# A change to a kernel

A Trainium2 kernel in raw Bass. Each change is traced through the code before it is run; then its result is given, and at the end why.

## The inputs

From the reference program:

~~~python
D_MODEL = 1024
BATCH = 1
SEQ = 256
DEPTH = 2
ATT_HEADS = 4
D_ATT = D_MODEL // 2
ATT_DV = D_ATT // ATT_HEADS
ATT_DK = ATT_DV // 2
CC_CH = D_MODEL // 4
CC_GROUPS = 4
CC_K = 31
SC_CH = D_MODEL // 4
SC_K = 3
D_MIX = D_ATT + CC_CH + SC_CH
Q_COLS = ATT_HEADS * 2 * ATT_DK
K_COLS = ATT_HEADS * 2 * ATT_DK
V_COLS = ATT_HEADS * ATT_DV
CC_COLS = 2 * CC_CH
SC_COLS = 3 * SC_CH
D_IN = Q_COLS + K_COLS + V_COLS + CC_COLS + SC_COLS
D_FF = ((8 * D_MODEL // 3 + 255) // 256) * 256
MEM_LEN = 256
XA_HEADS = 4
XA_HD = D_MODEL // XA_HEADS
Q_BLOCK = 128
EPS = 1e-6
kernel_name = "hymba_style_diffattn_conformer_shortconv_hybrid"
_drawn_inputs = setup_inputs
def setup_inputs(seed: int = 0) -> dict:
    key = jax.random.key(seed)
    ks = iter(jax.random.split(key, 40))
    def nrm(shape, scale):
        return jax.random.normal(next(ks), shape, jnp.float32) * scale
    def gain(shape):
        return 1.0 + nrm(shape, 0.02)
    L, D, F = DEPTH, D_MODEL, D_FF
    return {
        "x": nrm((BATCH, SEQ, D), 1.0),
        "mem": nrm((BATCH, MEM_LEN, D), 1.0),
        "ffn1_norm": gain((L, D)),
        "ffn1_w_gate": nrm((L, D, F), D ** -0.5),
        "ffn1_w_up": nrm((L, D, F), D ** -0.5),
        "ffn1_w_down": nrm((L, F, D), F ** -0.5),
        "mix_norm": gain((L, D)),
        "w_in": nrm((L, D, D_IN), D ** -0.5),
        "lam_q1": nrm((L, ATT_DK), 0.1),
        "lam_k1": nrm((L, ATT_DK), 0.1),
        "lam_q2": nrm((L, ATT_DK), 0.1),
        "lam_k2": nrm((L, ATT_DK), 0.1),
        "diff_subln": gain((L, ATT_DV)),
        "cc_dw": nrm((L, CC_K, CC_CH), CC_K ** -0.5),
        "cc_dw_b": nrm((L, CC_CH), 0.01),
        "cc_ln_g": gain((L, CC_CH)),
        "cc_ln_b": nrm((L, CC_CH), 0.01),
        "sc_dw": nrm((L, SC_K, SC_CH), SC_K ** -0.5),
        "w_out": nrm((L, D_MIX, D), D_MIX ** -0.5),
        "xa_norm": gain((L, D)),
        "mem_norm": gain((L, D)),
        "xa_wq": nrm((L, D, XA_HEADS * XA_HD), D ** -0.5),
        "xa_wkv": nrm((L, D, 2 * XA_HEADS * XA_HD), D ** -0.5),
        "xa_wo": nrm((L, XA_HEADS * XA_HD, D), D ** -0.5),
        "ffn2_norm": gain((L, D)),
        "ffn2_w_gate": nrm((L, D, F), D ** -0.5),
        "ffn2_w_up": nrm((L, D, F), D ** -0.5),
        "ffn2_w_down": nrm((L, F, D), F ** -0.5),
        "final_norm": gain((D,)),
    }
def setup_inputs(seed=0):
    import zlib
    import numpy as np
    out = dict(_drawn_inputs(seed))
    spreads = {}
    factors = {'ffn1_norm': 3.739,
     'lam_q1': 3.103,
     'lam_k2': 2.801,
     'diff_subln': 4.854,
     'cc_dw_b': 7.347,
     'cc_ln_g': 6.607,
     'cc_ln_b': 8.0,
     'xa_norm': 8.0,
     'mem_norm': 8.0,
     'ffn2_norm': 6.05,
     'final_norm': 2.745}
    for name, (base, spread) in spreads.items():
        noise = np.random.default_rng([zlib.crc32(name.encode()), seed]).standard_normal(out[name].shape)
        drawn = base * np.exp(spread * noise) if base else spread * noise
        out[name] = __import__('jax').numpy.asarray(drawn.astype(out[name].dtype))
    for name, factor in factors.items():
        out[name] = (out[name] * factor).astype(out[name].dtype)
    return out
~~~

## The kernel

This version passes the check below. Parts that the changes do not touch are left out, as marked.

~~~python
from contextlib import ExitStack
import concourse.bass as bass
from concourse import mybir
F32 = mybir.dt.float32
F32R = mybir.dt.float32r
BF16 = mybir.dt.bfloat16
ALU = mybir.AluOpType
ACT = mybir.ActivationFunctionType
AX_X = mybir.AxisListType.X
P = 128
EPS = 1e-6
NORMS = ("ffn1_norm", "mix_norm", "xa_norm", "ffn2_norm", "mem_norm")
D, T, L, F = 1024, 256, 2, 2816
# ... lines 14 to 16 left out
KD = D // P
TT = T // P
N = 512
CF = P
STEPS = F // CF
LAST = STEPS - 1
# ... lines 23 to 25 left out
SLOTS_H = 4
# ... lines 27 to 29 left out
FFN_BLOCKS = 3 * STEPS
MIDDLE = 11 + 8 + 4 + 4 + 4
NB = 2 * FFN_BLOCKS + MIDDLE
# ... lines 33 to 37 left out
        stage = f"ffn{f + 1}"
        for ks in head_parts(4 * l + 3 * f):
# ... lines 40 to 50 left out
    for stage, n in (("in", NIN), ("kv", NKV), ("out", NOUT), ("q", NQ), ("o", NO)):
# ... lines 52 to 55 left out
INDEX = {name: i for i, (name, width) in enumerate(RING_BLOCKS)}
def ring_places():
    place, before, at = [], [], 0
    for i, (_, w) in enumerate(RING_BLOCKS):
        at = 0 if at + w > RING else at
# ... lines 61 to 79 left out
K_ID = 0
K_MEAN = K_ID + P
K_DIST = K_MEAN + P
NCONST = K_DIST + TT * T
MASKED = 1e38
class Signals:
    def __init__(self, sem, events):
        self.sem, self.order, self.n, self.next = sem, {e: i for i, e in enumerate(events)}, len(events), 0
# ... lines 88 to 94 left out
def hymba_kernel(nc, x_d, mem_d, memT_d, w_d, par_d, const_d, fin_d, out_d):
    ctx = ExitStack()
    with ctx:
        def sb(name, shape, dt=F32):
            return ctx.enter_context(nc.sbuf_tensor(name, shape, dt))
        def sem(name):
            return ctx.enter_context(nc.semaphore(name))
# ... lines 102 to 106 left out
        x = sb("x", [P, TT, D])
        a = sb("a", [P, KD, 2, T], F32R)
        a_hi, a_lo = a[:, :, 0, :], a[:, :, 1, :]
        m_hi = sb("m_hi", [P, KD, T], F32R)
        m_lo = sb("m_lo", [P, KD, T], F32R)
        hT_hi = sb("hT_hi", [P, SLOTS_H, T], F32R)
        hT_lo = sb("hT_lo", [P, SLOTS_H, T], F32R)
        const = sb("const", [P, NCONST])
        ident = const[:, K_ID:K_ID + P]
# ... lines 116 to 121 stand in the diff
        var = sb("var", [P, TT])
        rinv = sb("rinv", [P, TT])
        ssm = sb("ssm", [P, TT])
        rmem = sb("rmem", [P, TT])
        junk = sb("junk", [P, D], BF16)
        zqk = sb("zqk", [P, 2, TT, N])
# ... lines 128 to 135 left out
        diag = scratch[:, 6 * T:7 * T]
        rinv_bc = scratch[:, 7 * T:8 * T]
        v_sb = sb("v_sb", [P, TT, N])
        u_sb = sb("u_sb", [P, TT, CC])
        gbc = sb("gbc", [P, TT, N])
# ... lines 141 to 146 left out
        acc = sb("acc", [P, 2, T])
# ... lines 148 to 155 left out
        kx = sb("kx", [P, TT, D])
        m_raw = kx[:, :, :].rearrange("p t n -> p (t n)").rearrange("p (k m) -> p k m", k=KD)
        vx = sb("vx", [P, TT, D])
        kxT = sb("kxT", [P, KD, T])
# ... lines 160 to 172 left out
        fing = gbc[:, :, :].rearrange("p t n -> p (t n)")
        y = vx
        GG = ctx.enter_context(nc.psum_tensor("G", [P, 4, N], F32))
        G = [GG[:, i, :] for i in range(4)]
        DB = [ctx.enter_context(nc.psum_tensor(f"D{i}", [P, N], F32)) for i in range(4)]
# ... lines 178 to 184 stand in the diff
        s_par = sem("params_loaded")
        s_mraw = sem("memT_loaded")
        s_out = sem("out_stored")
        w_in = [sem(f"w_loaded{i}") for i in range(LOADS)]
# ... lines 189 to 192 left out
        s_zero = sem("zeros_set")
# ... lines 194 to 201 left out
        s_rinv = sem("rinv_ready")
        s_diag = sem("diag_ready")
        s_bc = sem("rinv_in_psum")
        s_rbc = sem("rinv_broadcast")
        s_tail = sem("tail_copied")
        s_sum = sem("gate_up_summed")
        s_gu = sem("gate_up_scaled")
        s_silu = sem("silu_ready")
# ... lines 210 to 217 stand in the diff
        conv_act = signals("conv_act", ["sig", "uT", "gbc", "sT", "gbT", "std", "schi", "cchi"])
        conv_dve = signals("conv_dve", ["u", "gch", "acc", "sq", "sclo", "norm", "cclo"])
        conv_pool = signals("conv_pool", ["sc"])
        units = range(TT * HEADS)
# ... lines 222 to 239 left out
        for s_, first in ((xa_pe, "S2"), (xa_act, "pT1")):
# ... lines 241 to 243 left out
            s_.order = {e: i for i, e in enumerate(order)}
        XA_SPLITS = {4: (("o", 1), ("o", 2)), 6: (("o", 3),), 8: (("ffn2", ("gu", 0, 0, 4)),)}
# ... lines 246 to 249 left out
        def part(i):
            return slice(PLACE[i], PLACE[i] + RING_BLOCKS[i][1])
        def heads(l, stage):
            return [i for i, ((bl, bs, n), _) in enumerate(RING_BLOCKS)
                    if (bl, bs) == (l, stage) and (n in (0, 1, 2, 3) if stage in ("in", "q") else n[0] == "gu" and n[1] < 2)]
        def after_ffn(l, f):
            return heads(l, "in") if f == 0 else heads(l + 1, "ffn1") if l + 1 < L else []
# ... lines 257 to 265 stand in the diff
        def chunk(l, f, c):
            return 2 * STEPS * l + STEPS * f + c + 1
        def gain(norm, k):
            c = C_GAIN + 8 * NORMS.index(norm) + k
# ... lines 270 to 272 left out
        def tok(t):
            return slice(t * P, (t + 1) * P)
        def xT(k):
            bank, c = (G[2], DB[0], DB[2])[k // 2 if k < 4 else 2], (k - 4) // 2 if k > 5 else 0
            if k % 2:
                bank = (G[3], DB[1], DB[3])[k // 2 if k < 4 else 2]
            return bank[:, c * T:(c + 1) * T]
        def kv_banks(ch):
            return G[0:2] if ch % 2 == 0 else DB[2:4]
        block = ctx.enter_context(nc.Block())
        @block.sync
        def _(sp):
            def source(i):
# ... lines 286 to 291 left out
                base = l * NB + (0 if stage == "ffn1" else FFN_BLOCKS + MIDDLE)
# ... lines 293 to 303 left out
            def load(i):
                if BEFORE[i]:
                    sp.wait_ge(s_lo, BEFORE[i])
                src = source(i)
                n = src.shape[1]
                sp.dma_start(w_raw[:, part(i)].rearrange("p (a n) -> p a n", a=n), src).then_inc(w_in[i % LOADS], 16)
            def load_par(l):
                if l:
                    sp.wait_ge(s_alo, 32 * l)
                    sp.dma_start(par[:, 0:C_SUB], par_d[l:l + 1].rearrange("a p n -> (a p) n")[:, 0:C_SUB]
                                 ).then_inc(s_gain, 16)
                sp.dma_start(par[:, C_SUB:], par_d[l:l + 1].rearrange("a p n -> (a p) n")[:, C_SUB:]
                             ).then_inc(s_par, 16)
            for i, ((l, stage, n), _) in enumerate(RING_BLOCKS):
                load(i)
                if i in (1, 3, 5):
                    q = (i + 1) // 2
                    sp.dma_start(x[:, :, 2 * P * q:2 * P * (q + 1)],
                                 x_d[:, 2 * P * q:2 * P * (q + 1)].rearrange("(t p) n -> p t n", p=P)
                                 ).then_inc(s_x[q], 16)
                if i == 7:
                    sp.dma_start(const[:, K_MEAN:K_DIST], const_d[:, K_MEAN:K_DIST]).then_inc(s_mean, 16)
                if (l, stage, n) == (0, "ffn1", ("down", 0)):
                    load_par(0)
                if (stage, n) == ("ffn1", ("down", 4)):
                    sp.dma_start(m_raw, memT_d).then_inc(s_mraw, 16)
                if (stage, n) == ("ffn1", ("down", 5)):
                    sp.dma_start(vx[:, :, :], mem_d.rearrange("(t p) n -> p t n", p=P)).then_inc(s_mem, 16)
# ... lines 332 to 342 stand in the diff
            def rsqrt(out, mean_sq, v, n):
# ... lines 344 to 350 stand in the diff
            nc.gpsimd.memset(s_pad[:, :, :], 0.0)
            nc.gpsimd.memset(eps[:, :], EPS).then_inc(s_init, 1)
            pool.wait_ge(s_x[3], 16)
            pool.dma_start(const[:, K_DIST:], const_d[:, K_DIST:]).then_inc(s_const, 16)
            pool.drain()
            def norm(l, phase):
                pool.wait_ge(s_ssq, l * 4 + phase + 1)
                nc.gpsimd.tensor_tensor(var[:, :], ssq[:, 0, :], ssq[:, 1, :], ALU.add)
                pool.drain()
                rsqrt(rinv[:, :], var[:, :], var[:, :], TT).then_inc(s_rinv, 1)
            product = kxT[:, 0:2, :]
            def taps(out, src, weights_at, n, ks):
                table = par[:, weights_at:weights_at + 2 * n].rearrange("p (c j) -> p c j", c=2)
                for j in ks:
                    w = table[:, :, j:j + 1].to_broadcast([P, 2, T])
                    nc.gpsimd.tensor_tensor(out if j == ks[0] else product, src[:, :, j:j + T], w, ALU.mult)
                    if j != ks[0]:
                        pool.drain()
                        nc.gpsimd.tensor_tensor(out, out, product, ALU.add)
                    pool.drain()
            for l in range(L):
                norm(l, 0)
                pool.drain()
                pool.wait_ge(s_ssm, l + 1)
                rsqrt(rmem[:, :], ssm[:, :], var[:, :], TT).then_inc(s_rmem, 1)
                pool.drain()
                norm(l, 1)
                pool.wait_ge(conv_act.sem, conv_act.at(l, "gbT"))
                taps(accs[:, :, :], s_pad, C_SCW, KS, range(KS))
                nc.gpsimd.tensor_tensor(accs[:, :, :], accs[:, :, :], gbT[:, :, :], ALU.mult
                                        ).then_inc(conv_pool.sem, conv_pool.one("sc"))
                for t in range(TT):
                    pool.wait_ge(att_dve.sem, att_dve.at(l, f"sso{t}"))
                    nc.gpsimd.tensor_tensor(varo[:, t, :], sso[:, t, :], over_dv[:, 0:HEADS], ALU.mult)
                    pool.drain()
                    rsqrt(ro[:, t, :], varo[:, t, :], varo[:, t, :], HEADS
# ... lines 387 to 393 stand in the diff
            def split_block(i):
                if BEFORE[i]:
                    act.wait_ge(s_blk, BEFORE[i])
                act.wait_ge(w_in[i % LOADS], 16 * (i // LOADS + 1))
                A(w_hi[:, part(i)], w_raw[:, part(i)], ACT.Copy).then_inc(s_hi, 1)
            def split(l, stage, n):
                split_block(INDEX[l, stage, n] if stage[:3] == "ffn" else INDEX[l, stage, 0] + n)
            def a_hi_part(q, ks):
                for k in ks:
# ... lines 403 to 405 left out
                    A(a_hi[:, k, :], xT(k), ACT.Copy, scale=gain(NORMS[q % 4], k)).then_inc(s_ahi, 1)
            def squares(q, n):
                for t in range(TT):
                    act.drain()
                    if q:
                        act.wait_ge(s_xup, 4 * (q - 1) + 2 * n + t + 1)
                    elif t == 0:
                        act.wait_ge(s_x[2 * n], 16)
                        act.wait_ge(s_x[2 * n + 1], 16)
                    last = A(junk[:, 0:N], x[:, t, n * N:(n + 1) * N], ACT.Square, scale=D ** -0.5,
                             accum_out=ssq[:, n, t:t + 1])
                if n == 1:
                    last.then_inc(s_ssq, 1)
            def norm_start(q):
                squares(q, 0)
                a_hi_part(q, range(4))
                squares(q, 1)
                a_hi_part(q, range(4, 8))
            def first_norm():
                parts = head_parts(0)
                for p, ks in enumerate(parts):
                    a_hi_part(0, range(*ks))
# ... lines 428 to 442 stand in the diff
                A(tail[:, :, :], GG[:, 2 * (c % 2):2 * (c % 2) + 2, T:], ACT.Copy).then_inc(s_tail, 1)
            def silu(l, f, c):
                act.wait_ge(s_gu, chunk(l, f, c))
                A(sg[:, :], gu[:, 0, :], ACT.Silu).then_inc(s_silu, 1)
            def hidden_hi(l, f, c):
                act.wait_ge(s_h, chunk(l, f, c))
                A(hT_hi[:, c % SLOTS_H, :], hT[:, :], ACT.Copy).then_inc(s_hhi, 1)
            def broadcast(l, f):
                act.wait_ge(s_bc, 2 * l + f + 1)
                A(rinv_bc[:, :], DB[0][:, 0:T], ACT.Copy, scale=float(CC)).then_inc(s_rbc, 1)
            def memory_hi(l, k):
                act.wait_ge(s_mraw, 16 * l + 16)
                A(m_hi[:, k, :], m_raw[:, k, :], ACT.Copy, scale=gain("mem_norm", k)).then_inc(s_mhi, 1)
            def memory_squares(l, t):
                act.drain()
                act.wait_ge(s_mem, 16 * l + 16)
                last = A(junk[:, :], vx[:, t, :], ACT.Square, scale=D ** -0.5, accum_out=ssm[:, t:t + 1])
                if t == TT - 1:
                    last.then_inc(s_ssm, 1)
            def ffn(l, f):
# ... lines 463 to 465 left out
                else:
                    norm_start(4 * l + 3 * f)
                    split(l, stage, ("gu", 2, 0, 8))
                    split(l, stage, ("down", 0))
                    copy_tail(l, f, 0)
                    broadcast(l, f)
                    silu(l, f, 0)
                    hidden_hi(l, f, 0)
                for c in range(1, STEPS):
                    copy_tail(l, f, c)
# ... lines 476 to 496 stand in the diff
                    if f == 0 and 15 <= c < 17:
                        memory_squares(l, c - 15)
            def mixer(l):
                norm_start(4 * l + 1)
                split(l, "in", 4)
                act.wait_ge(s_rinv, l * 4 + 2)
                act.wait_ge(s_blk, INDEX[l, "in", 0] + 4)
                for t in range(TT):
                    last = A(sig[:, t, :], G[t][:, CC:2 * CC], ACT.Sigmoid, scale=rinv[:, t:t + 1])
# ... lines 506 to 508 left out
                A(u_pad[:, :, KC - 1:], DB[0][:, :].rearrange("p (c t) -> p c t", c=2), ACT.Copy
# ... lines 510 to 512 left out
                for t in range(TT):
                    last = A(gbc[:, t, :], G[2 + t][:, :], ACT.Copy, scale=rinv[:, t:t + 1])
# ... lines 515 to 518 left out
                A(s_pad[:, :, KS - 1:], DB[1][:, :].rearrange("p (c t) -> p c t", c=2), ACT.Copy
# ... lines 520 to 542 left out
                A(elam[:, :], lam2[:, :], ACT.Exp).then_inc(att_act.sem, att_act.one("elam"))
                act.wait_ge(s_rmem, l + 1)
                def exp(u):
                    W = P * (u // HEADS + 1)
                    act.wait_ge(att_dve.sem, att_dve.at(l, f"max{u}"))
                    for c in range(2):
                        last = A(e_sb[:, u % 2, c, 0:W], s_sb[:, c, 0:W], ACT.Exp, scale=SCALE,
                                 bias=nmx[:, u % 2, c:c + 1], accum_out=den[:, u % 2, c:c + 1])
# ... lines 551 to 558 left out
                for u in units:
                    split(l, "kv", u + 2)
                    if u == 5:
                        act.wait_ge(conv_pe.sem, conv_pe.at(l, "var"))
                        A(std[:, :], DB[3][:, 0:T], ACT.Sqrt, bias=eps[:, 0:1]).then_inc(conv_act.sem, conv_act.one("std"))
                    if u + 1 < len(units):
                        exp(u + 1)
                    if u == 5:
                        act.wait_ge(conv_pool.sem, conv_pool.at(l, "sc"))
                        A(a_hi[:, A_SC:A_SC + 2, :], accs[:, :, :], ACT.Copy).then_inc(conv_act.sem, conv_act.one("schi"))
                    if u == 7:
                        act.wait_ge(conv_dve.sem, conv_dve.at(l, "norm"))
                        for c in range(2):
                            A(sq[:, c, :], acc[:, c, :], ACT.Silu, scale=col(C_LNG + c), bias=col(C_LNB + c))
                        act.drain()
                        A(a_hi[:, A_CC:A_CC + 2, :], sq[:, :, :], ACT.Copy).then_inc(conv_act.sem, conv_act.one("cchi"))
# ... lines 575 to 594 left out
                def o_hi(t):
                    act.wait_ge(att_pe.sem, att_pe.at(l, f"oT{t}"))
                    A(a_hi[:, A_ATT:, tok(t)], G[2 + t][:, :].rearrange("p (h t) -> p h t", h=HEADS), ACT.Copy,
                      scale=gsub[:, 0:1]).then_inc(att_act.sem, att_act.one(f"oT{t}"))
# ... lines 599 to 608 left out
            def cross(l):
                norm_start(4 * l + 2)
                split(l, "q", 4)
                act.wait_ge(s_rinv, l * 4 + 3)
                def hq_copy(ch):
                    act.wait_ge(s_blk, INDEX[l, "q", 0] + 2 * ch + 4)
                    for t in range(TT):
                        last = A(hq[:, t, ch * N:(ch + 1) * N], G[2 * ch + t][:, :], ACT.Copy,
                                 scale=rinv[:, t:t + 1])
# ... lines 618 to 624 left out
                def exp(u):
                    act.wait_ge(xa_dve.sem, xa_dve.at(l, f"max{u}"))
                    A(e_x[:, u % 2, :], G[0][:, 0:T], ACT.Exp, scale=XSCALE, bias=nmx[:, u % 2, 0:1],
                      accum_out=den[:, u % 2, 0:1]).then_inc(xa_act.sem, xa_act.one(f"exp{u}"))
                def oT_hi(u):
                    h, t = u // 2, u % 2
                    act.wait_ge(xa_pe.sem, xa_pe.at(l, f"oT{u}"))
                    A(a_hi[:, 2 * h:2 * h + 2, tok(t)], G[3][:, 0:T].rearrange("p (k t) -> p k t", k=2),
                      ACT.Copy).then_inc(xa_act.sem, xa_act.one(f"oT{u}"))
# ... lines 634 to 661 left out
                for i in heads(l, "ffn2")[1:]:
                    split_block(i)
# ... lines 664 to 666 left out
            A(junk[:, 0:8], eps[:, :], ACT.Silu)
            for l in range(L):
                act.wait_ge(s_gain, 16 * l + 16)
                ffn(l, 0)
                act.wait_ge(s_par, 16 * l + 16)
# ... lines 672 to 684 stand in the diff
            def split_block(i):
                dve.wait_ge(s_hi, i)
                V.tensor_tensor(w_lo[:, part(i)], w_raw[:, part(i)], w_hi[:, part(i)].bitcast(F32), ALU.subtract
                                ).then_inc(s_lo, 1)
            def split(l, stage, n):
                split_block(INDEX[l, stage, n] if stage[:3] == "ffn" else INDEX[l, stage, 0] + n)
            def a_lo_part(q, ks):
                for k in ks:
                    dve.wait_ge(s_ahi, 8 * q + k + 1)
                    V.scalar_tensor_tensor(a_lo[:, k, :], xT(k), gain(NORMS[q % 4], k),
                                           a_hi[:, k, :].bitcast(F32), ALU.mult, ALU.subtract).then_inc(s_alo, 1)
            def x_update(n, factor):
                for t in range(TT):
                    xs = x[:, t, n * N:(n + 1) * N]
                    V.scalar_tensor_tensor(xs, DB[2 * n + t][:, :], factor, xs, ALU.mult, ALU.add
                                           ).then_inc(s_xup, 1)
            def first_half(q):
                dve.wait_ge(s_half, q + 1)
                x_update(0, FACTORS[q % 4])
            def second_half(q):
                dve.wait_ge(s_blk, last_of(q // 4, LAST_STAGES[q % 4]) + 1)
                x_update(1, FACTORS[q % 4])
            def norm_lo(q):
                a_lo_part(q, range(0, 2))
                second_half(q - 1)
                a_lo_part(q, range(2, 8))
            def first_norm():
                dve.wait_ge(w_in[0], 16)
                V.tensor_copy(w_hi[:, part(0)], w_raw[:, part(0)])
                dve.drain()
                V.tensor_tensor(w_lo[:, part(0)], w_raw[:, part(0)], w_hi[:, part(0)].bitcast(F32), ALU.subtract
                                ).then_inc(s_lo, 1)
                dve.wait_ge(s_gain, 16)
                parts = head_parts(0)
                for p, ks in enumerate(parts):
                    a_lo_part(0, range(*ks))
# ... lines 721 to 734 stand in the diff
                for t in range(TT):
                    last = V.tensor_scalar(diag[:, tok(t)], ident, rinv[:, t:t + 1], None, ALU.mult)
                last.then_inc(s_diag, 1)
            def pair_sum(l, f, c):
                dve.wait_ge(s_tail, chunk(l, f, c))
                V.tensor_tensor(gu[:, :, :], GG[:, 2 * (c % 2):2 * (c % 2) + 2, 0:T], tail[:, :, :], ALU.add
                                ).then_inc(s_sum, 1)
            def pair_scale(l, f, c):
                if c == 0:
                    dve.wait_ge(s_rbc, 2 * l + f + 1)
                dve.drain()
                V.tensor_tensor(gu[:, :, :], gu[:, :, :],
                                rinv_bc[:, :].rearrange("p (b t) -> p b t", b=1).to_broadcast([P, 2, T]), ALU.mult
                                ).then_inc(s_gu, 1)
            def hidden(l, f, c):
                dve.wait_ge(s_silu, chunk(l, f, c))
                V.tensor_tensor(hT[:, :], gu[:, 1, :], sg[:, :], ALU.mult).then_inc(s_h, 1)
            def hidden_lo(l, f, c):
                dve.wait_ge(s_hhi, chunk(l, f, c))
                V.tensor_tensor(hT_lo[:, c % SLOTS_H, :], hT[:, :], hT_hi[:, c % SLOTS_H, :].bitcast(F32),
                                ALU.subtract).then_inc(s_hlo, 1)
            def memory_lo(l, k):
                dve.wait_ge(s_mhi, KD * l + k + 1)
                V.scalar_tensor_tensor(m_lo[:, k, :], m_raw[:, k, :], gain("mem_norm", k),
                                       m_hi[:, k, :].bitcast(F32), ALU.mult, ALU.subtract).then_inc(s_mlo, 1)
            def ffn(l, f):
# ... lines 761 to 763 left out
                else:
                    norm_lo(4 * l + 3 * f)
                    rinv_diag(l, f)
                    split(l, stage, ("gu", 2, 0, 8))
                    split(l, stage, ("down", 0))
# ... lines 769 to 772 left out
                for c in range(1, STEPS):
                    pair_sum(l, f, c)
                    pair_scale(l, f, c)
# ... lines 776 to 798 stand in the diff
                dve.wait_ge(s_par, 16 * l + 16)
                for i in range(2):
                    q, k = C_LAM + 2 * i * DK, C_LAM + (2 * i + 1) * DK
                    last = V.scalar_tensor_tensor(lamj[:, i, :], par[:, q:q + DK], 1.0, par[:, k:k + DK],
                                                  ALU.mult, ALU.mult, accum_out=lam2[:, i:i + 1])
                last.then_inc(att_dve.sem, att_dve.one("lam2"))
                V.tensor_scalar(gsub[:, :], col(C_SUB), col(C_REST), None, ALU.mult)
                dve.wait_ge(s_rinv, l * 4 + 2)
                dve.wait_ge(conv_act.sem, conv_act.at(l, "sig"))
                for t in range(TT):
                    last = V.scalar_tensor_tensor(u_sb[:, t, :], G[t][:, 0:CC], rinv[:, t:t + 1], sig[:, t, :],
                                                  ALU.mult, ALU.mult)
                last.then_inc(conv_dve.sem, conv_dve.one("u"))
                split(l, "in", 5)
                def taps(ks):
                    for j in ks:
                        for c in range(2):
                            w = col(C_CCW + c * KC + j)
                            src = u_pad[:, c, j:j + T]
                            if j == 0:
                                last = V.tensor_scalar(acc[:, c, :], src, w, col(C_CCB + c), ALU.mult, ALU.add)
                            else:
                                last = V.scalar_tensor_tensor(acc[:, c, :], src, w, acc[:, c, :], ALU.mult, ALU.add)
                        dve.drain()
# ... lines 823 to 841 left out
                def scores(u):
# ... lines 843 to 853 left out
                    dve.drain()
                    V.reduce_max(mx[:, :], s_sb[:, :, 0:W], AX_X)
                    dve.drain()
                    V.tensor_scalar(nmx[:, u % 2, :], mx[:, :], -SCALE, None, ALU.mult
                                    ).then_inc(att_dve.sem, att_dve.one(f"max{u}"))
                def combine(u):
# ... lines 860 to 862 left out
                    dve.drain()
                    V.tensor_scalar(rden[:, 1:2], rden[:, 1:2], lam[:, 0:1], None, ALU.mult)
                    dve.drain()
                    V.tensor_scalar(e_sb[:, u % 2, 1, 0:W], e_sb[:, u % 2, 1, 0:W], rden[:, 1:2], None, ALU.mult)
                    dve.drain()
# ... lines 868 to 888 left out
                for u in units:
# ... lines 890 to 894 left out
                    if u == 3:
                        last.then_inc(conv_dve.sem, conv_dve.one("acc"))
                    if u == 4:
# ... lines 898 to 900 left out
                        dve.drain()
# ... lines 902 to 912 left out
                    if u == 6:
                        dve.wait_ge(conv_act.sem, conv_act.at(l, "std"))
                        V.reciprocal(std[:, :], std[:, :])
                        dve.drain()
                        for c in range(2):
                            last = V.tensor_tensor(acc[:, c, :], acc[:, c, :], std[:, :], ALU.mult)
                        last.then_inc(conv_dve.sem, conv_dve.one("norm"))
# ... lines 920 to 939 left out
            def cross(l):
# ... lines 941 to 944 left out
                def row_max(u):
                    dve.wait_ge(xa_pe.sem, xa_pe.at(l, f"S{u}"))
                    V.reduce_max(mx[:, u % 2:u % 2 + 1], G[0][:, 0:T], AX_X)
                    dve.drain()
                    V.tensor_scalar(nmx[:, u % 2, 0:1], mx[:, u % 2:u % 2 + 1], -XSCALE, None, ALU.mult
                                    ).then_inc(xa_dve.sem, xa_dve.one(f"max{u}"))
                def oT_lo(u):
                    h, t = u // 2, u % 2
                    dve.wait_ge(xa_act.sem, xa_act.at(l, f"oT{u}"))
                    V.tensor_tensor(a_lo[:, 2 * h:2 * h + 2, tok(t)],
                                    G[3][:, 0:T].rearrange("p (k t) -> p k t", k=2),
                                    a_hi[:, 2 * h:2 * h + 2, tok(t)].bitcast(F32), ALU.subtract
                                    ).then_inc(xa_dve.sem, xa_dve.one(f"oT{u}"))
                row_max(0)
                for u in range(10):
                    if u < 8:
                        dve.wait_ge(xa_act.sem, xa_act.at(l, f"exp{u}"))
                        V.reciprocal(rden[:, u % 4:u % 4 + 1], den[:, u % 2, 0:1]
# ... lines 963 to 968 left out
                        split(l, stage, n)
                for i in heads(l, "ffn2")[1:3]:
                    split_block(i)
# ... lines 972 to 994 stand in the diff
            TR = nc.tensor.transpose
            def weights(i):
                pe.wait_ge(s_lo, i + 1)
                return w_hi[:, part(i)], w_lo[:, part(i)]
            def product(out, hi, lo, whi, wlo, start, stop):
                M(out, hi, whi, start=start, stop=False)
                M(out, hi, wlo, start=False, stop=False)
                return M(out, lo, whi, start=False, stop=stop)
            def wide(l, stage, i, ahi, alo, banks, ks, cols=N, ready=None, between=None):
                whi, wlo = weights(INDEX[l, stage, i])
                for n, k in enumerate(ks):
# ... lines 1006 to 1009 left out
                    for t in range(TT):
                        last = product(banks[t][:, 0:cols], ahi[:, k, tok(t)], alo[:, k, tok(t)],
                                       whi[:, n * cols:(n + 1) * cols], wlo[:, n * cols:(n + 1) * cols],
                                       k == 0, k == KD - 1)
                last.then_inc(s_blk, 1)
            def down(l, stage, i, hi, lo, ks, start, between=None):
                whi, wlo = weights(INDEX[l, stage, i])
                for n, k in enumerate(ks):
                    if n == 1 and between is not None:
                        between()
                    for c in range(2):
                        w = slice(n * D + c * N, n * D + (c + 1) * N)
                        for t in range(TT):
                            last = product(DB[2 * c + t][:, :], hi[:, k, tok(t)], lo[:, k, tok(t)], whi[:, w],
                                           wlo[:, w], start and n == 0, False)
                last.then_inc(s_blk, 1)
            def last_down(q, hi, lo, ks):
                whi, wlo = weights(last_of(q // 4, LAST_STAGES[q % 4]))
                for c in range(2):
# ... lines 1029 to 1035 stand in the diff
                                           wlo[:, w], False, n == 1)
                    if c == 0:
                        last.then_inc(s_half, 1)
                last.then_inc(s_blk, 1)
            def x_transposes(q, ks):
                if q == 0:
                    pe.wait_ge(s_x[ks[0] // 2], 16)
                for k in ks:
                    for t in range(TT):
                        last = TR(xT(k)[:, tok(t)], x[:, t, k * P:(k + 1) * P], ident)
                    if k < 4 or q == 0:
                        last.then_inc(s_xT, 1)
                if ks[-1] == 7 and q:
# ... lines 1049 to 1057 left out
            def gate_up(l, f, c, ks, ready=None):
                for (bl, stage, n), _ in RING_BLOCKS:
                    if (bl, stage) == (l, f"ffn{f + 1}") and n[0:2] == ("gu", c) and n[2] <= ks[0] < n[3]:
                        k0, k1 = n[2:4]
                        whi, wlo = weights(INDEX[bl, stage, n])
                for k in ks:
                    if ready is not None:
                        pe.wait_ge(s_alo, ready + k + 1)
                    at = 2 * (k - k0) * P
                    gate, up = slice(at, at + P), slice(at + P, at + 2 * P)
                    both = a[:, k, :, :].rearrange("p a t -> p (a t)")
                    M(G[2 * (c % 2)], whi[:, gate], both, start=k == 0, stop=False)
                    M(G[2 * (c % 2) + 1], whi[:, up], both, start=k == 0, stop=False)
                    M(G[2 * (c % 2)][:, T:], wlo[:, gate], a[:, k, 0, :], start=False, stop=k == KD - 1)
                    last = M(G[2 * (c % 2) + 1][:, T:], wlo[:, up], a[:, k, 0, :], start=False, stop=k == KD - 1)
                    if k == k1 - 1:
                        last.then_inc(s_blk, 1)
            def transpose_pairs(src, banks, signals_, names):
                for b, bank in enumerate(banks):
                    for i in range(2):
                        for t in range(TT):
                            last = TR(bank[:, i * T + t * P:i * T + (t + 1) * P], src(t, 2 * b + i), ident)
                    if names[b]:
                        last.then_inc(signals_.sem, signals_.one(names[b]))
            def ffn(l, f):
                stage, q = f"ffn{f + 1}", 4 * l + 3 * f
                for k in range(0, KD, 2):
                    if k == 2 and q:
                        second_transposes(q)
                    gate_up(l, f, 0, range(k, k + 2), ready=8 * q)
# ... lines 1088 to 1100 stand in the diff
                    hidden_ready(c)
# ... lines 1102 to 1120 stand in the diff
                pe.wait_ge(conv_dve.sem, conv_dve.at(l, "u"))
                transpose_pairs(lambda t, i: u_sb[:, t, i * P:(i + 1) * P], [DB[0]], conv_pe, ["uT"])
                wide(l, "in", 5, a_hi, a_lo, G[2:4], range(4, 8))
                wide(l, "in", 6, a_hi, a_lo, G[0:2], range(8), cols=CC)
# ... lines 1125 to 1127 left out
                transpose_pairs(lambda t, i: gch[:, t, i * P:(i + 1) * P], [DB[1]], conv_pe, ["sT"])
                transpose_pairs(lambda t, i: gbc[:, t, i * P:(i + 1) * P], [DB[2]], conv_pe, ["gbT"])
# ... lines 1130 to 1132 left out
                transpose_pairs(lambda t, i: zqk[:, 0, t, i * P:(i + 1) * P], [DB[3], DB[0]], att_pe, ["qT0", "qT1"])
# ... lines 1134 to 1137 left out
                transpose_pairs(lambda t, i: zqk[:, 1, t, i * P:(i + 1) * P], [DB[1], DB[2]], att_pe, ["kT0", "kT1"])
# ... lines 1139 to 1164 left out
                pe.wait_ge(s_mlo, KD * (l + 1))
                def moment(event, src, bank):
                    if event == "mean":
                        pe.wait_ge(att_act.sem, att_act.at(l, "kv1"))
                    pe.wait_ge(conv_dve.sem, conv_dve.at(l, {"mean": "acc", "var": "sq"}[event]))
# ... lines 1170 to 1214 left out
            def cross(l):
# ... lines 1216 to 1258 left out
                for u in range(10):
# ... lines 1260 to 1269 left out
                    if u in XA_BLOCKS:
                        b = XA_BLOCKS[u]
                        pe.wait_ge(xa_dve.sem, xa_dve.at(l, f"oT{2 * b + 1}"))
                        down(l, "o", b, a_hi, a_lo, (2 * b, 2 * b + 1), b == 0,
                             between=(lambda: oT(7)) if b == 2 else None)
                pe.wait_ge(xa_dve.sem, xa_dve.at(l, "oT7"))
                last_down(4 * l + 2, a_hi, a_lo, (6, 7))
            def warm(n):
                for _ in range(n):
# ... lines 1279 to 1285 stand in the diff
                ffn(l, 0)
                mixer(l)
                cross(l)
                ffn(l, 1)
def kernel(**inputs):
# ... lines 1291 to 1297 left out
    stream = np.zeros((L * NB + AHEAD, P, BLOCK), np.float32)
    at = 0
# ... lines 1300 to 1304 left out
    def put_wide(w):
        put(w[:D // 2])
        put(w[D // 2:])
    for l in range(L):
        def ffn(n):
            gate, up, down = (a[f"ffn{n}_w_{k}"][l] for k in ("gate", "up", "down"))
# ... lines 1311 to 1354 left out
    const = np.zeros((P, NCONST), np.float32)
# ... lines 1356 to 1375 left out
~~~

## The check

Each version is built for the chip and then run in the instruction-level simulator with its race detector on. The run must end, and the outputs must be finite and agree with the reference within bounds. A version can fail by a data race, a semaphore race, a deadlock, NaN or inf, wrong values, a read of memory that it has not written, or a refusal by the build. The simulator fills memory that was never written with NaN and refuses most reads of bytes that still belong to an earlier tile.

## Change 1, to the kernel above

~~~diff
--- before.py
+++ after.py
@@ -116,6 +116,9 @@
         mean_w = const[:, K_MEAN:K_MEAN + P]
         par = sb("par", [P, NPAR])
         half = sb("half", [P, 8])
+        ssf = sb("ssf", [P, 5])
+        fbias = sb("fbias", [P, 2])
+        froot = sb("froot", [P, 2])
         over_dv = sb("over_dv", [P, 8])
         eps = sb("eps", [P, 8])
         ssq = sb("ssq", [P, 2, TT])
@@ -178,7 +181,7 @@
         s_x = [sem(f"x_loaded{i}") for i in range(4)]
         s_gain = sem("gains_loaded")
         s_mean = sem("mean_weights_loaded")
-        s_id = sem("identity_loaded")
+        s_id = sem("identity_made")
         s_const = sem("const_loaded")
         s_mem = sem("mem_loaded")
         s_fing = sem("final_gain_loaded")
@@ -210,8 +213,14 @@
         s_h = sem("h_ready")
         s_hhi = sem("hT_hi_ready")
         s_hlo = sem("hT_lo_ready")
+        s_piece = sem("last_piece_summed")
+        s_end = sem("last_x_updated")
+        s_sqr = sem("last_squares_ready")
+        s_bias = sem("last_bias_ready")
+        s_root = sem("last_root_ready")
+        s_recip = sem("last_rinv_ready")
         s_gained = sem("x_times_final_gain")
-        s_fin = [sem("final_ready0"), sem("final_ready1")]
+        s_fin = [sem(f"final_ready{i}") for i in range(4)]
         s_mhi = sem("mem_hi_ready")
         s_mlo = sem("mem_lo_ready")
         conv_pe = signals("conv_pe", ["uT", "sT", "gbT", "mean", "var"])
@@ -257,9 +266,9 @@
         def last_of(l, stage):
             n = {"ffn1": ("last",), "ffn2": ("last",), "out": NOUT - 1, "o": NO - 1}[stage]
             return INDEX[l, stage, n]
-        STAGES = ("ffn1", "in", "q", "ffn2")
         LAST_STAGES = ("ffn1", "out", "o", "ffn2")
         FACTORS = (0.5, 1.0, 1.0, 0.5)
+        ENDS = ((0, 0, N), (0, N, D), (1, 0, N), (1, N, N + N // 2), (1, N + N // 2, D))
         def gu_end(l, f, c):
             ks = head_parts(4 * l + 3 * f)[-1] if c < 2 else (4, 8) if (l, f, c) == (0, 0, 2) else (0, 8)
             return INDEX[l, f"ffn{f + 1}", ("gu", c) + ks] + 1
@@ -332,11 +341,10 @@
                 if (stage, n) == ("ffn2", ("down", 4)) and l + 1 < L:
                     load_par(l + 1)
             sp.dma_start(fing, fin_d).then_inc(s_fing, 16)
-            for n in range(2):
-                for t in reversed(range(TT)):
-                    w = slice(n * N, (n + 1) * N)
-                    sp.wait_ge(s_fin[t], n + 1)
-                    sp.dma_start(out_d[tok(t), w], y[:, t, w]).then_inc(s_out, 16)
+            for t, n in ((0, 0), (0, 1), (1, 1)):
+                w = slice(n * N, (n + 1) * N)
+                sp.wait_ge(s_fin[2 * t + n], 1)
+                sp.dma_start(out_d[tok(t), w], y[:, t, w]).then_inc(s_out, 16)
             sp.wait_ge(s_out, 2 * 16 * TT)
         @block.gpsimd
         def _(pool):
@@ -344,7 +352,10 @@
                 nc.gpsimd.tensor_tensor(v, mean_sq, eps[:, 0:n], ALU.add)
                 pool.drain()
                 return nc.gpsimd.tensor_tensor(out, v, half[:, 0:n], ALU.pow)
-            pool.dma_start(const[:, 0:P], const_d[:, 0:P]).then_inc(s_id, 16)
+            nc.gpsimd.memset(ident, 1.0)
+            pool.drain()
+            nc.gpsimd.affine_select(ident, ident, [[-1, P]], ALU.is_equal, 0.0, base=0, channel_multiplier=1
+                                    ).then_inc(s_id, 1)
             nc.gpsimd.memset(half[:, :], -0.5)
             nc.gpsimd.memset(over_dv[:, :], 1.0 / DV)
             nc.gpsimd.memset(u_pad[:, :, :], 0.0)
@@ -387,7 +398,9 @@
                           ).then_inc(att_pool.sem, att_pool.one(f"ro{t}"))
                 norm(l, 2)
                 norm(l, 3)
-            norm(L, 0)
+            pool.wait_ge(s_fing, 16)
+            pool.wait_ge(s_end, 3)
+            nc.gpsimd.tensor_tensor(y[:, 1, 0:N], x[:, 1, 0:N], fing[:, 0:N], ALU.mult).then_inc(s_gained, 1)
         @block.scalar
         def _(act):
             A = nc.scalar.activation
@@ -428,15 +441,14 @@
                     split(0, "ffn1", ("gu", 1) + ks)
                     if p < 3:
                         split(0, "ffn1", ("gu", 0) + parts[p + 1])
-                    if p == 1:
-                        squares(0, 0)
+                    if p in (1, 2):
+                        squares(0, p - 1)
                 split(0, "ffn1", ("gu", 2, 0, 4))
                 copy_tail(0, 0, 0)
-                squares(0, 1)
                 split(0, "ffn1", ("gu", 2, 4, 8))
                 broadcast(0, 0)
+                split(0, "ffn1", ("down", 0))
                 silu(0, 0, 0)
-                split(0, "ffn1", ("down", 0))
                 hidden_hi(0, 0, 0)
             def copy_tail(l, f, c):
                 act.wait_ge(s_blk, gu_end(l, f, c))
@@ -476,21 +488,19 @@
                     if c + 2 < STEPS:
                         split(l, stage, ("gu", c + 2, 0, 8))
                     if c == STEPS - 2:
-                        split(l, stage, ("down", c - 1))
+                        split(l, stage, ("last",))
                     nexts = after_ffn(l, f) if c == LAST else []
                     for i in nexts[0:1]:
                         split_block(i)
                     silu(l, f, c)
-                    for i in nexts[1:2]:
-                        split_block(i)
                     if c < STEPS - 4:
                         split(l, stage, ("down", c))
                     if c == STEPS - 3:
                         split(l, stage, ("down", c - 1))
-                    if c == STEPS - 2:
-                        split(l, stage, ("last",))
                     hidden_hi(l, f, c)
-                    for i in nexts[2:]:
+                    if c == STEPS - 3:
+                        split(l, stage, ("down", c))
+                    for i in nexts[1:]:
                         split_block(i)
                     if f == 0 and 7 <= c < 15:
                         memory_hi(l, c - 7)
@@ -672,13 +682,21 @@
                 mixer(l)
                 cross(l)
                 ffn(l, 1)
-            squares(4 * L, 0)
-            squares(4 * L, 1)
+            A(junk[:, 0:8], eps[:, :], ACT.Sqrt)
+            for p, (t, lo, hi) in enumerate(ENDS):
+                act.drain()
+                act.wait_ge(s_end, p + 1)
+                A(junk[:, lo:hi], x[:, t, lo:hi], ACT.Square, scale=D ** -0.5, accum_out=ssf[:, p:p + 1]
+                  ).then_inc(s_sqr, 1)
+                if p in (1, 4):
+                    act.drain()
+                    act.wait_ge(s_bias, t + 1)
+                    A(froot[:, t:t + 1], ssf[:, p:p + 1], ACT.Sqrt, bias=fbias[:, t:t + 1]).then_inc(s_root, 1)
+            act.wait_ge(s_recip, 2)
             act.wait_ge(s_gained, 1)
-            act.wait_ge(s_rinv, 4 * L + 1)
-            for n in range(2):
-                w = slice(n * N, (n + 1) * N)
-                A(y[:, 0, w], y[:, 0, w], ACT.Copy, scale=rinv[:, 0:1]).then_inc(s_fin[0], 1)
+            A(y[:, 1, 0:N], y[:, 1, 0:N], ACT.Copy, scale=rinv[:, 1:2]).then_inc(s_fin[2], 1)
+            act.wait_ge(s_fin[2], 1)
+            act.dma_start(out_d[tok(1), 0:N], y[:, 1, 0:N]).then_inc(s_out, 16)
         @block.vector
         def _(dve):
             V = nc.vector
@@ -721,14 +739,14 @@
                     split(0, "ffn1", ("gu", 1) + ks)
                     if p < 3:
                         split(0, "ffn1", ("gu", 0) + parts[p + 1])
+                dve.wait_ge(s_id, 1)
+                rinv_diag(0, 0)
                 split(0, "ffn1", ("gu", 2, 0, 4))
                 pair_sum(0, 0, 0)
-                dve.wait_ge(s_id, 16)
-                rinv_diag(0, 0)
                 split(0, "ffn1", ("gu", 2, 4, 8))
                 pair_scale(0, 0, 0)
+                split(0, "ffn1", ("down", 0))
                 hidden(0, 0, 0)
-                split(0, "ffn1", ("down", 0))
                 hidden_lo(0, 0, 0)
             def rinv_diag(l, f):
                 dve.wait_ge(s_rinv, 4 * l + 3 * f + 1)
@@ -776,23 +794,23 @@
                     if c + 2 < STEPS:
                         split(l, stage, ("gu", c + 2, 0, 8))
                     if c == STEPS - 2:
-                        split(l, stage, ("down", c - 1))
+                        split(l, stage, ("last",))
                     nexts = after_ffn(l, f) if c == LAST else []
                     hidden(l, f, c)
-                    for i in nexts[0:2]:
-                        split_block(i)
                     if c < STEPS - 4:
                         split(l, stage, ("down", c))
                     if c == STEPS - 3:
                         split(l, stage, ("down", c - 1))
-                    if c == STEPS - 2:
-                        split(l, stage, ("last",))
                     hidden_lo(l, f, c)
-                    for i in nexts[2:]:
+                    if c == STEPS - 3:
+                        split(l, stage, ("down", c))
+                    for i in nexts[0:3]:
                         split_block(i)
                     if f == 0 and 7 <= c < 15:
                         memory_lo(l, c - 7)
-                first_half(4 * l + 3 * f)
+                if after_ffn(l, f):
+                    first_half(4 * l + 3 * f)
+                    split_block(after_ffn(l, f)[3])
             def mixer(l):
                 norm_lo(4 * l + 1)
                 split(l, "in", 4)
@@ -972,23 +990,50 @@
                 first_half(4 * l + 2)
                 split_block(heads(l, "ffn2")[3])
             lamj = v_sb[:, 0, 0:2 * DK].rearrange("p (a k) -> p a k", a=2)
-            V.memset(acc[:, :, :], 0.0).then_inc(s_zero, 1)
+            V.memset(acc[:, 0, 0:P], 0.0)
+            V.memset(acc[:, 1, :], 0.0).then_inc(s_zero, 1)
             dve.wait_ge(s_init, 1)
             for l in range(L):
                 ffn(l, 0)
                 mixer(l)
                 cross(l)
                 ffn(l, 1)
-            second_half(4 * L - 1)
+            def update(p):
+                t, lo, hi = ENDS[p]
+                n = lo // N
+                dve.wait_ge(s_piece, p + 1)
+                V.scalar_tensor_tensor(x[:, t, lo:hi], DB[2 * n + t][:, lo - n * N:hi - n * N], 0.5, x[:, t, lo:hi],
+                                       ALU.mult, ALU.add).then_inc(s_end, 1)
+            def gained(t, n):
+                w = slice(n * N, (n + 1) * N)
+                V.tensor_tensor(y[:, t, w], x[:, t, w], fing[:, w], ALU.mult)
+            def scaled(t, n):
+                w = slice(n * N, (n + 1) * N)
+                V.tensor_scalar(y[:, t, w], y[:, t, w], rinv[:, t:t + 1], None, ALU.mult).then_inc(s_fin[2 * t + n], 1)
+            def inverse(t):
+                dve.wait_ge(s_root, t + 1)
+                V.reciprocal(rinv[:, t:t + 1], froot[:, t:t + 1]).then_inc(s_recip, 1)
+                dve.drain()
             dve.wait_ge(s_fing, 16)
+            update(0)
             dve.drain()
-            for t in range(TT):
-                V.tensor_tensor(y[:, t, :], x[:, t, :], fing, ALU.mult).then_inc(s_gained, 1)
+            gained(0, 0)
+            dve.wait_ge(s_sqr, 1)
+            V.tensor_scalar(fbias[:, 0:1], ssf[:, 0:1], EPS, None, ALU.add).then_inc(s_bias, 1)
+            update(1)
             dve.drain()
-            dve.wait_ge(s_rinv, 4 * L + 1)
-            for n in range(2):
-                w = slice(n * N, (n + 1) * N)
-                V.tensor_scalar(y[:, 1, w], y[:, 1, w], rinv[:, 1:2], None, ALU.mult).then_inc(s_fin[1], 1)
+            gained(0, 1)
+            update(2)
+            inverse(0)
+            update(3)
+            update(4)
+            dve.wait_ge(s_sqr, 4)
+            V.scalar_tensor_tensor(fbias[:, 1:2], ssf[:, 2:3], EPS, ssf[:, 3:4], ALU.add, ALU.add).then_inc(s_bias, 1)
+            scaled(0, 0)
+            gained(1, 1)
+            inverse(1)
+            scaled(1, 1)
+            scaled(0, 1)
         @block.tensor
         def _(pe):
             M = nc.tensor.matmul
@@ -1029,7 +1074,7 @@
                     for n, k in enumerate(ks):
                         w = slice(n * D + c * N, n * D + (c + 1) * N)
                         for t in range(TT):
-                            if (c, n, t) == (1, 1, 1) and q < 4 * L - 1:
+                            if (c, n, t) == (1, 1, 1):
                                 pe.wait_ge(s_xup, 4 * q + 2)
                                 x_transposes(q + 1, range(4))
                             last = product(DB[2 * c + t][:, :], hi[:, k, tok(t)], lo[:, k, tok(t)], whi[:, w],
@@ -1088,13 +1133,12 @@
                     if q == 0 and k + 2 < KD:
                         x_transposes(q, range(k + 2, k + 4))
                     gate_up(l, f, 1, range(k, k + 2))
-                def broadcast():
-                    pe.wait_ge(s_diag, 2 * l + f + 1)
-                    for t in range(TT):
-                        last = M(DB[0][:, tok(t)], mean_w, diag[:, tok(t)], start=True, stop=True)
-                    last.then_inc(s_bc, 1)
-                if q:
-                    broadcast()
+                if q == 0:
+                    pe.wait_ge(s_mean, 16)
+                pe.wait_ge(s_diag, 2 * l + f + 1)
+                for t in range(TT):
+                    last = M(DB[0][:, tok(t)], mean_w, diag[:, tok(t)], start=True, stop=True)
+                last.then_inc(s_bc, 1)
                 def hidden_ready(c):
                     pe.wait_ge(s_hlo, chunk(l, f, c))
                 def down_chunk(c):
@@ -1102,19 +1146,25 @@
                     down(l, stage, ("down", c), hT_hi, hT_lo, (c % SLOTS_H,), c == 0)
                 for c in range(2, STEPS):
                     pe.wait_ge(s_sum, chunk(l, f, c - 2))
-                    if (q, c) == (0, 2):
-                        gate_up(l, f, c, range(0, 4))
-                        pe.wait_ge(s_mean, 16)
-                        broadcast()
-                        gate_up(l, f, c, range(4, 8))
-                    else:
-                        gate_up(l, f, c, range(KD))
+                    for ks in ((0, 4), (4, 8)) if (q, c) == (0, 2) else ((0, 8),):
+                        gate_up(l, f, c, range(*ks))
                     if c < STEPS - 2:
                         down_chunk(c - 2)
                 down_chunk(STEPS - 4)
                 down_chunk(STEPS - 3)
                 hidden_ready(LAST)
-                last_down(q, hT_hi, hT_lo, ((STEPS - 2) % SLOTS_H, LAST % SLOTS_H))
+                ks = ((STEPS - 2) % SLOTS_H, LAST % SLOTS_H)
+                if q < 4 * L - 1:
+                    last_down(q, hT_hi, hT_lo, ks)
+                    return
+                whi, wlo = weights(last_of(l, stage))
+                for t, at, end in ENDS:
+                    c = at // N
+                    for n, k in enumerate(ks):
+                        w = slice(n * D + at, n * D + end)
+                        last = product(DB[2 * c + t][:, at - c * N:end - c * N], hT_hi[:, k, tok(t)], hT_lo[:, k, tok(t)],
+                                       whi[:, w], wlo[:, w], False, n == 1 and end % N == 0)
+                    last.then_inc(s_piece, 1)
             def mixer(l):
                 first_blocks(l, "in", 4 * l + 1)
                 wide(l, "in", 4, a_hi, a_lo, G[2:4], range(4))
@@ -1279,7 +1329,7 @@
                     M(DB[3][:, 0:T], acc[:, 0, 0:P], acc[:, 1, :], start=True, stop=True)
             pe.wait_ge(s_zero, 1)
             warm(4)
-            pe.wait_ge(s_id, 16)
+            pe.wait_ge(s_id, 1)
             x_transposes(0, range(2))
             warm(1)
             for l in range(L):
~~~

### Trace

1. The hunks, in order.
 - New SBUF `ssf` [P,5], `fbias` and `froot` [P,2]: 36 bytes per partition.
 - `s_id` is renamed. New semaphores `s_piece`, `s_end`, `s_sqr`, `s_bias`, `s_root`, `s_recip`. `s_fin` has four entries.
 - `ENDS` has five pieces of the last x update.
 - Sync stores three output quarters; ACT stores the fourth.
 - Pool builds `ident` with memset and `affine_select`, and at the end computes `y[:, 1, 0:N]`.
 - ACT `first_norm` moves `squares` and the split of `("down", 0)`.
 - ACT and DVE `ffn` move the splits of the late blocks and the heads.
 - The ACT tail does Square, Sqrt and one scale.
 - DVE `first_norm` moves `rinv_diag`; `acc` is zeroed only in part; the DVE tail is rewritten.
 - PE: `last_down` loses a condition, the broadcast moves, the last product is cut by `ENDS`, and `s_id` is awaited at 1.

2. Identity. `memset(ident, 1.0)`, a drain, then `affine_select` with pattern [-1, P], base 0 and multiplier 1: p - i == 0 keeps 1.0, else 0.0. The increment of 1 meets the waits `pe.wait_ge(s_id, 1)` and `dve.wait_ge(s_id, 1)`. The target is SBUF, which Pool may write. Closed.

3. Warm operands. PE reads `acc[:, 0, 0:P]` and `acc[:, 1, :]`, and both memsets cover exactly these. `acc[:, 0, P:]` is first written by tap j == 0. Closed.

4. Does any split leave ring order, which `s_hi` and `s_lo` count? Old order near the end: gu(21), down(18), down(19), last. New order: at c = 19 gu(21), down(18), then down(19) after `hidden_hi`; at c = 20 last. It is the same. Could splitting `last` before `silu(20)` deadlock on `BEFORE`? Even if it needed down(19) consumed, PE needs `s_hlo` of chunk 19, which both engines produced in the previous trip, and gate_up(21) needs only `s_sum` of chunk 19. Closed whatever the ring size.

5. Heads. ACT splits nexts[0], then [1:]; DVE splits [0:3], then [3] after `first_half`. PE increments `s_half` after c == 0, before its wait on `s_xup`, so `first_half` can run. The old DVE code split all four before `first_half`, so none needed the end of `last_down`. `cross` likewise treats heads as indices 0 to 3. Closed.

6. First norm. `squares(0, 1)` at p == 2 waits on `s_x[3]`, issued after load 5; ACT needs loads 5 and 6 there anyway. Pool then gives `s_rinv` = 1, DVE builds `diag`, and PE waits on `s_mean` and `s_diag` 1 before writing DB[0]. xT(2), in DB[0], was read before `s_alo` reached 3, which `gate_up` awaited. `down_chunk(0)` waits for hidden 0, which follows `s_rbc`. Closed.

7. Statistics at the end. Row tile 0: fbias = ssf0 + EPS, root of ssf1 + fbias. Row tile 1: ssf2 + EPS + ssf3, then ssf4. `s_sqr` at 1 and at 4 cover the reads of ssf0 and ssf2..3. `s_root` reaches 2 and `s_recip` reaches 2. Values are right, and `fin` indices 0, 1, 3 (Sync) and 2 (ACT) each get one increment. `s_out` reaches 64. No cycle appears.

8. PE pieces against DVE updates, in banks. Banks are `DB[2 * c + t]`:
 - p0 (0, 0:512): DB[0]
 - p1 (0, 512:1024): DB[2]
 - p2 (1, 0:512): DB[1]
 - p3 (1, 512:768): DB[3], columns 0:256
 - p4 (1, 768:1024): DB[3], columns 256:512

 After p3 `last.then_inc(s_piece, 1)` makes 4, and PE goes straight on to p4, six matmuls into DB[3], with no wait. DVE's `update(3)` does `dve.wait_ge(s_piece, 4)` and reads `DB[3][:, 0:256]`. Does anything hold p4 until that read is done? The PE loop over `ENDS` contains no `wait_ge`. Does anything hold `update(3)` until p4 is done? It waits only for 4; `update(4)` waits for 5. The bytes are disjoint, but bank and all four quadrants are the same. The Trainium skill's PSUM page says TensorE writing and VectorE reading one bank and quadrant collide even on disjoint columns, and need a semaphore guard by bank. This stays open as a conflict.

9. Would timing keep them apart? DVE runs `gained(0, 1)`, `update(2)` and `inverse(0)` before `update(3)`, while PE runs p2, p3 and p4. p2 is six matmuls of 512 columns, p3 and p4 six of 256 each. The DVE work between `s_piece` 2 and `update(3)` is about three ops of 512 elements, near 2 us, close to the end of p3. Overlap with p4 is likely, and in any case no wait orders them. Elsewhere the code avoids this: `pair_sum` waits for ACT's `copy_tail` on the same banks, and `first_half` reads DB[0:2] while PE fills DB[2:4].

10. Same-engine order in the DVE tail. `update(4)` writes `x[:, 1, 768:1024]`. Then come a wait on `s_sqr` 4, the `fbias` op, `scaled(0, 0)`, and `gained(1, 1)`, which reads `x[:, 1, 512:1024]`. `s_sqr` 4 follows `s_end` 4, so it covers `update(3)` only; no drain stands after `update(4)`. The Vector engine page says a same-engine read after write needs a semaphore, though one intervening op was measured to be enough on silicon. As an ordering claim this is a second unordered pair. By contrast `gained(0, 0)` and `gained(0, 1)` each follow a drain.

11. Other tail reads. Pool's `y[:, 1, 0:N]` waits for `s_end` 3 and `s_fing`; ACT waits for `s_gained` and `s_recip` 2; ACT's DMA waits for `s_fin[2]`. `inverse(1)` drains before `scaled(1, 1)`. These close.

12. Weighing. Build, splits, startup and values hold. The first fault expected is in the last FFN: PE writing the second half of DB[3] while DVE reads the first half with no ordering. The missing drain before `gained(1, 1)` comes next and falls in the same class. The forecast is a race report, most likely on the DB[3] bank.

Verdict before the run: it fails with a data race (chance of passing: 10 in 100).

### Result

The version failed with a data race.

~~~text
PsumBankConflict: PSUM bank conflict (core 0): DVE READ(D3) and the earlier PE WRITE(D3) both use PSUM bank 7, partitions 0-31, and nothing orders them: the earlier instruction is PE instruction #5907 and engine DVE is only synchronized with PE instructions through #5901.
Prior Instruction I-11497 :  PE Matmult out=[dt.float32@D3_set+256:[[512, 128], [1, 256]]] in=[dt.float32r@w_hi_set+5888:[[6144, 128], [1, 256]], dt.float32r@hT_lo_set+384:[[1024, 128], [1, 128]]] start_tensor_calc=False stop_tensor_calc=True tile_size=(128, 128) tile_position=(0, 0)  update:S[last_piece_summed]++1
Current Instruction I-4841 : DVE TensorScalarPtr wait:S[last_piece_summed]>=4 out=[dt.float32@x_set+1536:[[2048, 128], [1, 256]]] in=[dt.float32@D3_set:[[512, 128], [1, 256]], 0.5, dt.float32@x_set+1536:[[2048, 128], [1, 256]]] op0=AluOpType.mult reverse0=False op1=AluOpType.add reverse1=False apply_transpose=False is_tensor_scalar_addr=False is_scalar_tensor_tensor=True is_tensor_tensor_scan=False negate_second_output=False  update:S[last_x_updated]++1
~~~

## Trying a fix

Step 8 found it: PE #5907, p4's last matmul at D3+256, meets `update(3)`, whose wait for 4 orders DVE only through #5901, on bank 7. `update(3)` must wait for 5, since PE then has no later write. Step 10's missing drain is mended too.

~~~diff
--- before.py
+++ after.py
@@ -1002,5 +1002,5 @@
                 t, lo, hi = ENDS[p]
                 n = lo // N
-                dve.wait_ge(s_piece, p + 1)
+                dve.wait_ge(s_piece, p + 1 if p < 3 else len(ENDS))
                 V.scalar_tensor_tensor(x[:, t, lo:hi], DB[2 * n + t][:, lo - n * N:hi - n * N], 0.5, x[:, t, lo:hi],
                                        ALU.mult, ALU.add).then_inc(s_end, 1)
@@ -1031,4 +1031,5 @@
             V.scalar_tensor_tensor(fbias[:, 1:2], ssf[:, 2:3], EPS, ssf[:, 3:4], ALU.add, ALU.add).then_inc(s_bias, 1)
             scaled(0, 0)
+            dve.drain()
             gained(1, 1)
             inverse(1)
~~~

Both reads of DB[3] now follow the fifth increment of `s_piece`, so no PE write remains to meet them; the other pieces lie in separate banks. PE waits for nothing in its last loop, so the later wait closes no cycle. The drain orders `update(4)` before `gained(1, 1)`. Counts and space stay the same. What remains is a fault in the tail that the first report hid, such as another pair on one engine. Chance of passing: 88 in 100.

The patched version passed the check.

The pass bears out the bank cause; the patched version was not run on a chip. The patch cures the conflict: `update(3)` now follows PE's last write to `DB[3]`. It gives up the overlap of `update(3)` with the fifth piece, which cutting the half in two had allowed. A PE wait for `s_end` 4 before that piece would order the pair too, untried. No run tested the drain alone, so its need is not proven.

## Why change 1 failed

The rule that decides is the Trainium skill's PSUM page: a TensorE write and a VectorE read of one bank and quadrant collide when they coincide, disjoint columns included, so the guard goes by bank. Before the change the call `second_half(4 * L - 1)` waited on `s_blk` for the whole last block of the kernel, after which PE wrote neither `DB[2]` nor `DB[3]`.

On a chip, accesses that coincide raise `PSUM_COLLISION` and mostly give wrong reads, by that page. Whether they coincide in a given run is timing, not run.

The trace in hindsight. The forecast was right. Step 8 decided it, with bank, columns and count as the message has them.

Step 9's aside, "`first_half` reads DB[0:2] while PE fills DB[2:4]", is true: `x_update(0, ...)` reads `DB[0]` and `DB[1]`, and the `c == 1` products of `last_down` write `DB[2]` and `DB[3]`. Its "near 2 us" is an estimate and carries no weight.

Step 10's missing drain between `update(4)` and `gained(1, 1)` was not reported, since the run ended at the bank conflict. The patched version adds `dve.drain()` before `gained(1, 1)` together with the other hunk, so whether the check would have refused its absence is not settled.

Step 4 judged ring order with `BEFORE` and lines of `ffn` left out, and step 5 argued from the old order; no fault there was reported, and the patched version keeps those splits.

To carry over. When a matmul output is cut into smaller pieces so that VectorE or ScalarE can start sooner, map each piece to its PSUM bank and quadrants. Where a later piece writes the bank and quadrant that the reader of an earlier piece uses, either the reader must wait for that later piece or the later piece must wait for the reader.
